# A change to a kernel

A Trainium2 kernel in raw Bass. Each change is traced through the code before it is run; then its result is given, and at the end why.

## The inputs

From the reference program:

~~~python
D_MODEL = 1024
BATCH = 1
SEQ = 256
DEPTH = 1
CONV_WIDTH = 512
CONV_K = 31
HGRN_HEADS = 4
HGRN_DK = 128
HGRN_DV = 128
HGRN_KW = HGRN_HEADS * HGRN_DK
HGRN_VW = HGRN_HEADS * HGRN_DV
CHUNK = 64
MEM_LEN = 256
XA_HEADS = 4
XA_HEAD_DIM = D_MODEL // XA_HEADS
N_GROUPS = 4
EXPERTS_PER_GROUP = 8
N_EXPERTS = N_GROUPS * EXPERTS_PER_GROUP
TOP_K = 2
D_FF = 512
EPS = 1e-6
ROUTER_BIAS_SCALE = 0.01
_COLS = (CONV_WIDTH, CONV_WIDTH, HGRN_KW, HGRN_KW, HGRN_VW, HGRN_VW, D_MODEL, D_MODEL)
IN_COLS = sum(_COLS)
SPLITS = [sum(_COLS[:i]) for i in range(1, len(_COLS))]
DEPTH_2 = 2
GRID_W = 64
CTX_LEN = 256
HEAD_DIM = 64
NA_HEADS = D_MODEL // 2 // HEAD_DIM
NA_WIN_ROWS = 8
NA_WIN_COLS = 16
DIFF_HEAD_DIM = 64
DIFF_V_DIM = 2 * DIFF_HEAD_DIM
DIFF_HEADS = D_MODEL // 2 // DIFF_V_DIM
NA_WIDTH = NA_HEADS * HEAD_DIM
DIFF_QK_WIDTH = DIFF_HEADS * 2 * DIFF_HEAD_DIM
DIFF_V_WIDTH = DIFF_HEADS * DIFF_V_DIM
ATTN_OUT_WIDTH = NA_WIDTH + DIFF_V_WIDTH
CONV_WIDTH_2 = 3
def setup_inputs(seed=0):
    out = dict(first_inputs(seed))
    for name, value in second_inputs(seed + 1).items():
        if name != "x":
            out[name + "_2"] = value
    return out
def setup_inputs(seed=0):
    import zlib
    import numpy as np
    out = dict(_drawn_inputs(seed))
    spreads = {}
    factors = {'norm_mix_g': 2.85,
     'conv_ln_b': 13.709,
     'hgrn_onorm_g': 5.743,
     'norm_xa_g': 8.0,
     'norm_mem_g': 3.864,
     'router_group_b': 64.0,
     'router_expert_b': 21.376,
     'na_rpb_2': 4.899,
     'conv_b': 8.0,
     'conv_ln_g': 8.0,
     'norm_ffn_g': 8.0}
    for name, (base, spread) in spreads.items():
        noise = np.random.default_rng([zlib.crc32(name.encode()), seed]).standard_normal(out[name].shape)
        drawn = base * np.exp(spread * noise) if base else spread * noise
        out[name] = jnp.asarray(drawn.astype(out[name].dtype))
    for name, factor in factors.items():
        out[name] = (out[name] * factor).astype(out[name].dtype)
    return out
~~~

## The kernel

This version passes the check below. Parts that the changes do not touch are left out, as marked.

~~~python
from contextlib import ExitStack
import concourse.bass as bass
from concourse import mybir
F32 = mybir.dt.float32
U32 = mybir.dt.uint32
I32 = mybir.dt.int32
F32R = mybir.dt.float32r
ALU = mybir.AluOpType
ACT = mybir.ActivationFunctionType
AX = mybir.AxisListType
P = 128
T = 256
TT = T // P
D = 1024
KC = D // P
# ... lines 16 to 20 left out
XD = D // XH
GROUPS, PER_GROUP = 4, 8
EXPERTS = GROUPS * PER_GROUP
FF = 512
PLACES = 64
# ... lines 26 to 56 left out
U_FFN[0] = U_MOE + 3 * EXPERTS
# ... lines 58 to 78 left out
def program(nc, x_in, mem, norm_mix_g, w_in, conv_w, conv_b, conv_ln_g, conv_ln_b, conv_w_out, hgrn_lb_logits,
# ... lines 80 to 84 left out
    ctx = ExitStack()
    with ctx:
        def sb(name, shape, dt=F32):
            return ctx.enter_context(nc.sbuf_tensor(name, shape, dt))
        def sem(name):
            return ctx.enter_context(nc.semaphore(name))
        with ExitStack() as between:
            x_split, w_split, d_split, h_split = (
                between.enter_context(nc.sbuf_tensor(name, shape, F32R))
                for name, shape in (("x_split", [P, 2, KC, T]), ("w_split", [P, 2, 2, 2, KC, P]), ("d_split", [P, 2, 2, D]),
                                    ("h_split", [P, 2, 2, T])))
        with ExitStack() as between:
# ... lines 97 to 102 stand in the diff
        x = sb("x", [P, TT, D])
        side = sb("side", [P, 2, TT * D])
        cx = side[:, 0, :].rearrange("p (t d) -> p t d", t=TT)
        xn = side[:, 1, :].rearrange("p (t d) -> p t d", t=TT)
        gate_b = sb("gate_b", [P, D])
        mats = sb("mats", [P, 3, P])
        desc = sb("desc", [P, PER_GROUP + 4 + KC])
        cols = sb("cols", [P, 4, P])
        means = sb("means", [P, 2, P])
        tmp = sb("tmp", [P, 512])
        eps = sb("eps", [P, 1])
# ... lines 114 to 117 left out
        router_w = sb("router_w", [P, KC, GROUPS + EXPERTS])
        router_b = sb("router_b", [P, GROUPS + EXPERTS])
        comb = sb("comb", [P, TT, EXPERTS])
# ... lines 121 to 123 left out
        small = sb("small", [P, 96])
        lbc = sb("lbc", [P, 2, CC])
        subln = sb("subln", [P, 1])
        zero = sb("zero", [P, 1])
# ... lines 128 to 131 left out
        lo = ctx.enter_context(nc.psum_tensor("lo", [P, 4, 512], F32))
        hi = ctx.enter_context(nc.psum_tensor("hi", [P, 4, 512], F32))
        ident, flip8, rot = mats[:, 0, :], mats[:, 1, :], mats[:, 2, :]
        def part(at, *shape):
            n = 1
            for s in shape:
                n *= s
            v = scratch[:, at:at + n]
            if len(shape) == 1:
                return v
            if len(shape) == 2:
                return v.rearrange("p (a b) -> p a b", a=shape[0])
            return v.rearrange("p (a b c) -> p a b c", a=shape[0], b=shape[1])
        def htpart(at, *shape):
            v = ht[:, :, :].rearrange("p a b -> p (a b)")
            n = 1
            for s in shape:
                n *= s
            v = v[:, at:at + n]
            return v if len(shape) == 1 else v.rearrange("p (a b) -> p a b", a=shape[0])
        unit_loaded = [sem(f"unit_loaded{s}") for s in range(RING)]
        unit_used = [sem(f"unit_used{s}") for s in range(RING)]
        x_loaded, mem_loaded, ctx_loaded = sem("x_loaded"), sem("mem_loaded"), sem("ctx_loaded")
        mats_loaded, rows_loaded, consts_loaded, bias_loaded = (sem(n + "_loaded") for n in ("mats", "rows", "consts", "bias"))
        gain_loaded, out_stored = sem("gain_loaded"), sem("out_stored")
        dve_chain, act_chain = sem("dve_chain"), sem("act_chain")
        set_up = sem("set_up")
        cols_turned, cols_ready = sem("cols_turned"), sem("cols_ready")
        col_math = sem("col_math")
        norm_sq, norm_std, norm_xn = sem("norm_sq"), sem("norm_std"), sem("norm_xn")
        norm_turned, norm_ready = sem("norm_turned"), sem("norm_ready")
        x_ready = sem("x_ready")
# ... lines 164 to 237 left out
        block = ctx.enter_context(nc.Block())
        cg_sig, upad, acc = part(0, CC, T), part(1024, CC, 286), part(2168, CC, T)
        qT, kT, cum = part(3192, CC, T), part(4216, CC, T), part(5240, CC, T)
        eb = [part(6264, CC, T), part(0, CC, T)]
        qk = [part(7288, CC, T), part(1024, CC, T)]
        grT = part(8312, CC, T)
        vtok = side[:, 1, 0:TT * CW].rearrange("p (t n) -> p t n", t=TT)
        gcT, grT2 = part(9336, KC, T), part(11384, KC, T)
        ST = ht[:, 0:CC, 0:T].rearrange("p h (t s) -> p h t s", t=TT)
        S01 = ht[:, CC:CC + 2, 0:T].rearrange("p a (b s) -> p a b s", b=2)
        oN = part(4216, CC, T)
        reset = gate_b[:]
        merged = side[:, 1, :].rearrange("p (c t) -> p c t", c=KC)
        LEVELS = 7
        xq, xk, xv = part(4096, KC, T), part(6144, KC, T), part(0, TT, D)
        xp, xpt, xo = part(2048, XH, TT, T), part(12 * D, 2, 2, T), part(4096, KC, T)
# ... lines 254 to 261 stand in the diff
        dn_sg, dn_h = (side[:, 1, 4 * T * a:4 * T * a + 4 * T].rearrange("p (f t) -> p f t", f=4) for a in range(2))
        mrow = [(part(13440 + P + PLACES, 2 * T), tmp[:])[m % 2] for m in range(VECTORS)]
        mrow[16] = part(12288, 2 * T)
        mbank = [hi[:, m % 4, :] for m in range(MOD_LEVELS)] + [hi[:, 1, :], lo[:, 2, :], lo[:, 3, :], lo[:, 2, :], lo[:, 2, :], lo[:, 3, :]]
        tbank = mbank[0:MOD_LEVELS] + [lo[:, 1, :]] + mbank[MOD_LEVELS + 1:]
        fold = desc[:, PER_GROUP:PER_GROUP + 4]
        moe_gain = desc[:, PER_GROUP + 4:PER_GROUP + 4 + KC]
        qe, qo, kaT, va = part(0, CC, T), part(1024, CC, T), part(2048, CC, KEYS), part(4096, 4, CW)
        qbe, qbo, kbT, vb = part(6144, CC, T), part(7168, CC, T), part(8192, CC, KEYS), part(10240, 4, CW)
        ap_, apt = part(12288, 4, KEYS), htpart(3072, 4, T)
        rawq, rawk = part(12288, CC, T), part(13312, CC, T)
        rtmp = htpart(2048, CC, T)
        dO, dsq = part(0, CC, T), part(1024, CC, T)
# ... lines 275 to 278 left out
        un = vm = merged
        mix_u = sem("mix_u")
        mix_cg, mix_q, mix_f, mix_v, mix_g, mix_gate = (sem("mix_" + n) for n in ("cg", "q", "f", "v", "g", "gate"))
        mix_fk, mix_ln_f, mix_scan, conv_step = (sem(n) for n in ("mix_fk", "mix_ln_f", "mix_scan", "conv_step"))
        rope_loaded = sem("rope_loaded")
        lev_diff, lev_exp, lev_qk, lev_s, lev_kept = (sem("lev_" + n) for n in ("diff", "exp", "qk", "s", "kept"))
        rms_sq, rms_ms, rms_std = (sem("rms_" + n) for n in ("sq", "ms", "std"))
        fm_turned, fm_copied, mix_mm, mix_math, cn_act = (sem(n) for n in ("fm_turned", "fm_copied", "mix_mm", "mix_math", "cn_act"))
        xa_q, xa_k, xa_v, xa_v1, xa_s, xa_nm, xa_e, xa_p, xa_t, xa_pt, xa_pv, xa_o = (
            sem("xa_" + n) for n in ("q", "k", "v", "v1", "s", "nm", "e", "p", "t", "pt", "pv", "o"))
        rt_mm, rt_comb, rt_flag, act_in, act_out = (sem(n) for n in ("rt_mm", "rt_comb", "rt_flag", "act_in", "act_out"))
# ... lines 290 to 296 stand in the diff
        g_half, g_sum, g_silu, u_sum, h_mul, h_hi, h_lo = (sem(n) for n in ("g_half", "g_sum", "g_silu", "u_sum", "h_mul", "h_hi", "h_lo"))
        ev_half, ev_done, sq_done, st_done, sd_done, rs_done = (sem(n) for n in ("ev_half", "ev_done", "sq_done", "st_done", "sd_done", "rs_done"))
        un_done, xn_hi, xn_lo = sem("un_done"), sem("xn_hi"), sem("xn_lo")
        xg_ready, fin_sq, out_ready = (sem(n) for n in ("xg_ready", "fin_sq", "out_ready"))
        xs_hi, xs_lo, gs_hi, gs_lo, ds_hi, ds_lo = (sem(n) for n in ("xs_hi", "xs_lo", "gs_hi", "gs_lo", "ds_hi", "ds_lo"))
        at_copied, at_rot, at_math = (sem("at_" + n) for n in ("copied", "rot", "math"))
        na_bias, na_s, na_nm, na_e, na_p, na_t, na_pt, na_pv, na_o = (
            sem("na_" + n) for n in ("bias", "s", "nm", "e", "p", "t", "pt", "pv", "o"))
        df_s, df_nm, df_e, df_p, df_t, df_pt, df_pv, df_o, df_n = (
            sem("df_" + n) for n in ("s", "nm", "e", "p", "t", "pt", "pv", "o", "n"))
        cm_half, cm_out, cm_u, cm_tap, cm_v = (sem("cm_" + n) for n in ("half", "out", "u", "tap", "v"))
        @block.sync
        def _(sp):
# ... lines 310 to 326 left out
            def mod_units(m):
                for j in range(2):
                    cols_unit(u_mod(m) + j, mod_w_2[m // NMOD], D * (m % NMOD) + 512 * j)
# ... lines 330 to 351 left out
            with sp.Fori(0, EXPERTS // 2) as i:
# ... lines 353 to 357 left out
            with sp.If(sp.value_load(overflow[0:1, 0:1], min_val=0, max_val=1)):
                with sp.Fori(0, EXPERTS) as e:
# ... lines 360 to 402 left out
        def _(pool):
            for dst, src in ((masks, k_masks), (desc[:, 0:PER_GROUP + 4], k_desc), (moe_gain, norm_ffn_g[0].rearrange("(p c) -> p c", p=P)), (scratch[:, 13440:13440 + P + PLACES], k_rank)):
# ... lines 405 to 426 left out
        def _(act):
# ... lines 428 to 430 left out
            def norm_stats(r, src, turned=0, ready=None, squares=xn):
# ... lines 432 to 434 left out
                for t in range(TT):
                    if ready:
                        act.wait_ge(ready[0], TT * ready[1] - TT + t + 1)
                    act.activation(squares[:, t, :], src[:, t, :], ACT.Square, accum_out=ss[:, t:t + 1]).then_inc(norm_sq, 1)
                    act.wait_ge(norm_sq, TT * r + t + 1)
                    act.activation(std[:, t:t + 1], ss[:, t:t + 1], ACT.Sqrt, bias=eps[:], scale=1.0 / D).then_inc(norm_std, 1)
            def norm_out(i, off, scale, shift=None):
                for c in range(4, KC):
                    act.wait_ge(norm_turned, 4 * i + c // 2 + 1)
                    act.activation(ht[:, c, off:off + T] if off is not None else merged[:, c, :], hi[:, c // 2, (c % 2) * T:(c % 2 + 1) * T], ACT.Identity,
                                   scale=scale[:, c:c + 1], bias=shift[:, c:c + 1] if shift is not None else 0.0
# ... lines 446 to 450 left out
            for at, v in vec:
                s = v.rearrange("a (c p) -> (a c) p", p=P)
                act.dma_start(rows[at:at + s.shape[0], 0, :], s).then_inc(rows_loaded, 16)
# ... lines 454 to 467 left out
            def mod_copied(m):
                wait_used(act, u_mod(m) + 1)
                act.activation(mrow[m], mbank[m], ACT.Copy).then_inc(md_copied, 1)
            def mod_cols(m):
                act.wait_ge(md_turned, m + 1)
                act.activation(mod[:, m // NMOD, m % NMOD].rearrange("p v c -> p (v c)"), tbank[m][:, 0:2 * KC], ACT.Copy).then_inc(md_cols, 1)
            for j in range(10):
                if j in (1, 2, 3, 5):
                    src, dst, fun, done = {1: (lo[:, 2:4, :], cg_sig, ACT.Sigmoid, mix_cg), 2: (lo[:, 0:2, :], qT, ACT.Silu, mix_q),
                                           3: (lo[:, 2:4, :], cum, ACT.Sigmoid, mix_f), 5: (lo[:, 2:4, :], grT, ACT.Silu, mix_g)}[j]
                    wait_used(act, u_in(j))
                    act.activation(dst, src, fun).then_inc(done, 1)
# ... lines 480 to 501 left out
            act.activation(eb[1][:, 0, :], hi[:, 1, 0:T], ACT.Sqrt, bias=eps[:], scale=1.0).then_inc(rms_std, 1)
            act.wait_ge(mix_math, 2)
            for c in range(CC):
                act.activation(acc[:, c, :], acc[:, c, :], ACT.Silu, scale=col(R_LNG + c), bias=col(R_LNB + c)).then_inc(cn_act, 1)
# ... lines 506 to 508 left out
            link(act.activation(eb[0], hi[:, 0:2, :], ACT.Ln, bias=eps[:], scale=1.0))
            act.activation(eb[0], eb[0], ACT.Exp, scale=-0.5).then_inc(rms_std, 1)
# ... lines 511 to 513 left out
            def round_up(n, w, dst, step, it=None):
# ... lines 515 to 517 left out
                act.activation(dst, w, ACT.Copy).then_inc(gs_hi, 1)
            def round_down(n, w, b, step, it=None):
# ... lines 520 to 522 left out
                act.activation(d_split[:, b, 0], w, ACT.Copy).then_inc(ds_hi, 1)
            def round_x(rows, ready=None):
                for h in range(2):
                    if ready:
                        act.wait_ge(ready, 2 * h + 2)
                    act.activation(x_split[:, 0, 4 * h:4 * h + 4], rows[:, 4 * h:4 * h + 4], ACT.Copy).then_inc(xs_hi, 1)
# ... lines 529 to 542 left out
            norm_stats(2, cx, squares=part(8192, TT, D))
# ... lines 544 to 546 left out
            act.activation(xq[:, 0:4, :], lo[:, 0:2, :], ACT.Copy).then_inc(xa_q, 1)
# ... lines 548 to 552 left out
            act.activation(xq[:, 4:8, :], lo[:, 2:4, :], ACT.Copy).then_inc(xa_q, 1)
# ... lines 554 to 557 left out
            act.activation(xv[:, :, 0:512], lo[:, 0:2, :], ACT.Copy).then_inc(xa_v, 1)
            for k in range(6, 10):
                xa_step(k)
            for h in range(XH):
                act.wait_ge(xa_nm, h + 1)
                for t in range(TT):
                    act.activation(xp[:, h, t, :], hi[:, h, t * T:t * T + T], ACT.Exp, scale=XD ** -0.5,
                                   bias=small[:, 16 + 2 * h + t:17 + 2 * h + t],
                                   accum_out=small[:, 24 + 2 * h + t:25 + 2 * h + t]).then_inc(xa_e, 1)
            for h in range(XH):
                act.wait_ge(xa_t, h + 1)
                act.activation(xpt[:, h % 2], lo[:, h % 2, :], ACT.Copy).then_inc(xa_pt, 1)
# ... lines 570 to 574 left out
            norm_out(3, 0, moe_gain)
            mod_cols(16)
            act.wait_ge(fm_turned, 1)
            act.activation(cT, hi[:, :, :], ACT.Copy).then_inc(fm_copied, 1)
            act.wait_ge(fm_copied, 1)
            act.activation(part(8192, KC, T), cT, ACT.Square).then_inc(rms_sq, 1)
            mod_copied(17)
            act.wait_ge(rms_ms, 3)
            act.activation(rstd_c, hi[:, 0, 0:T], ACT.Sqrt, bias=eps[:], scale=P / D).then_inc(rms_std, 1)
            mod_cols(17)
            act.wait_ge(act_in, 1)
# ... lines 586 to 594 stand in the diff
                act.activation(ex_sg, lo[:, 0, :], ACT.Silu).then_inc(ex_sgd, 1)
# ... lines 596 to 606 stand in the diff
                    for f in range(4):
                        act.wait_ge(dn_gu, e * 4 + (f + 1))
                        act.activation(dn_sg[:, f, :], lo[:, f, 0:T], ACT.Silu).then_inc(dn_sgd, 1)
            def round_piece(q):
                for n, _, _ in source(q):
                    wait_unit(act, n)
                if q >= SLOTS:
                    act.wait_ge(piece_done, q - SLOTS + 1)
                parts = source(q)
                for n, w, k in parts:
                    act.activation(wp[:, q % SLOTS, 0, k:k + w.shape[1], :], w, ACT.Copy).then_inc(piece_hi, 2 // len(parts))
# ... lines 618 to 620 left out
            def norm_hi(use, c, shift, dst, src):
                act.wait_ge(un_done, KC * use + c + 1)
                act.activation(dst, src, ACT.Identity, bias=shift[:, c:c + 1], scale=1.0).then_inc(xn_hi, 1)
            def hidden_hi(f, s):
                act.wait_ge(h_mul, FTILES * f + s + 1)
                act.activation(hs[:, s % 8, 0], ub[:, s % 2], ACT.Copy).then_inc(h_hi, 1)
            def up_tile(f, s):
# ... lines 628 to 631 left out
                act.activation(sg[:, s % 2], lo[:, 2 * (s % 2), T:2 * T], ACT.Copy).then_inc(g_half, 1)
# ... lines 633 to 647 left out
            def deviation(use):
# ... lines 649 to 651 left out
                act.activation(rstd_x if use else rstd_c, lo[:, 3, 0:T], ACT.Sqrt, bias=eps[:], scale=P / D).then_inc(sd_done, 1)
# ... lines 653 to 664 left out
            def ffn(f, use=None, meanwhile=None, between=None):
                for s in range(FTILES):
                    up_tile(f, s)
                    if between:
                        between(s)
# ... lines 670 to 681 left out
            norm_stats(4, x, squares=part(8192, TT, D))
            def residual_columns(s):
                if s == 3:
                    act.wait_ge(fm_turned, 2)
                    act.activation(xT, hi[:, :, :], ACT.Copy).then_inc(fm_copied, 1)
# ... lines 687 to 689 left out
                elif s == 6:
                    act.wait_ge(rms_ms, 4)
                    act.activation(rstd_x, hi[:, 0, 0:T], ACT.Sqrt, bias=eps[:], scale=P / D).then_inc(rms_std, 1)
# ... lines 693 to 703 left out
            act.activation(qe[0:HD], lo[0:HD, 0:2, :], ACT.Copy).then_inc(at_copied, 1)
            act.activation(qo[HD:P], lo[HD:P, 0:2, :], ACT.Copy).then_inc(at_copied, 1)
            wait_used(act, U_ATT + 1)
            act.activation(kaT, hi[:, :, :], ACT.Copy).then_inc(at_copied, 1)
            wait_used(act, U_ATT + 3)
            act.activation(rawq, hi[:, 0:2, :], ACT.Copy).then_inc(at_copied, 1)
            wait_used(act, U_ATT + 4)
            act.activation(rawk, lo[:, :, 0:T], ACT.Copy).then_inc(at_copied, 1)
            act.activation(kbT[:, :, T:KEYS], lo[:, :, T:KEYS], ACT.Copy).then_inc(at_copied, 1)
            wait_used(act, U_ATT + 5)
            act.activation(vb, hi[:, :, :], ACT.Copy).then_inc(at_copied, 1)
# ... lines 715 to 717 left out
            def na_exp(h):
                b = 2 * (h % 2)
                act.wait_ge(na_nm, h + 1)
                for t in range(TT):
                    act.activation(ap_[:, b + t, :], hi[:, b + t, :], ACT.Exp, scale=HD ** -0.5,
                                   bias=small[:, 48 + b + t:49 + b + t],
                                   accum_out=small[:, 52 + b + t:53 + b + t]).then_inc(na_e, 1)
            def na_copy(h):
                act.wait_ge(na_t, h + 1)
                act.activation(apt, lo[:, 0:2, :], ACT.Copy).then_inc(na_pt, 1)
# ... lines 728 to 733 left out
            for h in range(DH):
                act.wait_ge(df_nm, h + 1)
                for m in range(4):
                    act.activation(ap_[:, m, :], hi[:, m, :], ACT.Exp, scale=HD ** -0.5, bias=small[:, 48 + m:49 + m],
                                   accum_out=small[:, 52 + m:53 + m]).then_inc(df_e, 1)
                act.wait_ge(df_t, h + 1)
                act.activation(apt, lo[:, 0:2, :], ACT.Copy).then_inc(df_pt, 1)
# ... lines 741 to 743 left out
            link(act.activation(dsq, hi[:, 0:2, :], ACT.Ln, bias=eps[:], scale=1.0))
            act.activation(dsq, dsq, ACT.Exp, scale=-0.5).then_inc(rms_std, 1)
            act.activation(hs[:, 0:CC, 0, :], mergeT[:, 0:CC, :], ACT.Copy).then_inc(xs_hi, 1)
            act.wait_ge(df_n, 1)
            act.activation(hs[:, CC:KC, 0, :], mergeT[:, CC:KC, :], ACT.Copy).then_inc(xs_hi, 1)
# ... lines 749 to 759 left out
            def cm_halves(i):
# ... lines 761 to 765 left out
                act.activation(sg[:, i // 3 % 2], lo[:, i % 4, T:2 * T], ACT.Copy).then_inc(cm_half, 1)
            def cm_hidden_hi(c):
                act.wait_ge(cm_v, c + 1)
                act.activation(hs[:, c, 0], vm[:, c], ACT.Copy).then_inc(xs_hi, 1)
            for c in range(KC):
# ... lines 771 to 776 left out
                act.activation(vm[:, c], ub[:, c % 2], ACT.Copy, scale=col(R3_CONV2 + KC + c, 1, 2)).then_inc(cm_tap, 1)
# ... lines 778 to 785 left out
            def output_squares(d):
                if d:
                    act.wait_ge(fm_turned, 2 + d)
                    for t in range(TT):
                        c = (d - 1) // 2 * P
                        act.activation(cT[:, d - 1, t * P:t * P + P], lo[:, 2 * t + (d - 1) % 2, c:c + P], ACT.Square,
                                       accum_out=small[:, KC * t + d - 1:KC * t + d]).then_inc(fin_sq, 1)
# ... lines 793 to 796 left out
            act.activation(std[:], ss[:], ACT.Sqrt, bias=eps[:], scale=1.0 / D).then_inc(rms_std, 1)
        @block.tensor
        def _(pe):
            def mm(dst, lhsT, rhs, start=True, stop=True, **kw):
                return pe.matmul(dst, lhsT, rhs, start=start, stop=stop, **kw)
            def keep_busy(bank, n):
                for _ in range(n):
                    mm(bank[:, 0:3 * P], ident, mats[:].rearrange("p a n -> p (a n)"), skip_group_check=True)
            def to_features(n, dst, rhs, chunks, last=True):
# ... lines 806 to 963 left out
            def down_step(step, total, j, i, n, buf):
                pe.wait_ge(ds_lo, total)
                for k in range(2):
                    for t in range(TT):
                        for xh, wh in halves:
                            ins = mm(buf(t, j), x_split[:, xh, 2 * i + k, t * P:t * P + P], d_split[:, step % 2, wh, k * 512:k * 512 + 512],
                                     i + k + xh + wh == 0, i == 3 and k == 1 and wh == 1, skip_group_check=True)
# ... lines 971 to 1031 left out
            for t in range(TT):
                for k in range(KC):
                    ins = mm(lo[:, 0, t * 64:t * 64 + GROUPS + EXPERTS], ht_tile(k, t), router_w[:, k, :], k == 0, k == KC - 1)
# ... lines 1035 to 1043 left out
            for c in range(KC):
                ins = mm(hi[:, 0, 0:T], means[:, 1, :], part(8192, KC, T)[:, c, :], c == 0, c == KC - 1)
# ... lines 1046 to 1049 left out
            ranks, counts = lo[:, 1, 0:TT * EXPERTS].rearrange("p (t n) -> p t n", t=TT), lo[:, 1, TT * EXPERTS:(TT + 1) * EXPERTS]
# ... lines 1051 to 1056 left out
            pe.wait_ge(rms_std, 3)
            for t in range(TT):
                for h in range(2):
                    ins = mm(hi[:, 2 * t + h, :], zero[:].broadcast_to([P, P]), x[:, 0, 0:512], True, False, skip_group_check=True)
            ins.then_inc(ex_back_turned, 1)
            def gather():
                for c in range(KC):
                    for t in range(TT):
                        ins = mm(lo[:, 2 + c // 4, (c % 4) * P:(c % 4 + 1) * P], xn[:, t, c * P:c * P + P], onehot[:, t], t == 0, t == 1)
                    if c % 4 == 3:
                        ins.then_inc(ex_gathered, 1)
# ... lines 1068 to 1074 stand in the diff
            with pe.Fori(0, EXPERTS // 2) as i:
                def places(e, n, bank, lhsT, k, rhs, chunks):
                    ins = mm(lo[PLACES * e:PLACES * e + PLACES, bank, :], lhsT[:, k, PLACES * e:PLACES * e + PLACES], rhs,
                             k == 0, k == chunks - 1, tile_position=(0, PLACES * e))
                    return ins
                pe.wait_ge(ex_hg, i * 2 + 2)
                for bank in range(2):
# ... lines 1082 to 1087 stand in the diff
                        for e in range(2):
# ... lines 1089 to 1095 stand in the diff
                pe.wait_ge(ex_hd, i + 1)
                for f in range(4):
                    ins = pe.transpose(lo[:, 0, f * P:f * P + P], ex_h[:, f * P:f * P + P], ident)
                ins.then_inc(ex_turned, 1)
                pe.wait_ge(ex_weighted, i + 1)
                for t in range(TT):
                    ins = pe.transpose(lo[:, 1, t * P:t * P + P], weighted[:, t].rearrange("p e s -> p (e s)"), ident)
                ins.then_inc(ex_back_turned, 1)
                pe.wait_ge(ex_hTd, i + 1)
                pe.wait_ge(ex_hg, i * 2 + 4)
                n = U_MOE + 4
                for e in range(2):
                    wait_unit(pe, n + e, i)
                for h in range(2):
                    for k in range(4):
                        for e in range(2):
                            ins = places(e, n + e, 2 + h, ex_hT, k, as_rows(n + e)[:, k, h * 512:h * 512 + 512], 4)
# ... lines 1113 to 1118 stand in the diff
            with pe.If(pe.value_load(overflow[0:1, 0:1], min_val=0, max_val=1)):
                with pe.Fori(0, EXPERTS) as e:
                    pe.wait_ge(dn_loaded, e * 48 + 32)
                    for f in range(4):
                        for j in range(2):
                            w = dn_w[:, j, :].rearrange("p (k n) -> p k n", k=KC)
                            for k in range(KC):
                                ins = mm(lo[:, f, j * T:j * T + T], w[:, k, f * P:f * P + P], ht_all(k), k == 0, k == KC - 1)
                        ins.then_inc(dn_gu, 1)
                    w = dn_w[:, 0, :].rearrange("p (k n) -> p k n", k=4)
                    pe.wait_ge(dn_loaded, e * 48 + 48)
# ... lines 1130 to 1136 left out
            def step(q, dst, k, n, rhs):
                ins = mm(dst, wp[:, q % SLOTS, 0, k, :], rhs[:, k].rearrange("p a t -> p (a t)"), k == 0, False, skip_group_check=True)
                if k < len(freed(q)):
                    ins.then_inc(unit_used[freed(q)[k] % RING], 1)
                ins = mm(dst[:, 0:T], wp[:, q % SLOTS, 1, k, :], rhs[:, k, 0], False, k == n - 1, skip_group_check=True)
# ... lines 1142 to 1170 left out
            def squared(use, d):
# ... lines 1172 to 1174 left out
                mm(lo[:, 3, 0:T], means[:, 1, :], sq[:, d % 2], d == 0, d == KC - 1, skip_group_check=True).then_inc(st_done, 1)
# ... lines 1176 to 1215 left out
            def ffn(f, use, before, stats, between=None):
                for s in range(FTILES):
                    up_tile(f, s, use, before)
                    if between:
                        between(s)
# ... lines 1221 to 1278 left out
            def turn(h, rows_of, ready, done):
# ... lines 1280 to 1284 left out
                ins.then_inc(done, 1)
# ... lines 1286 to 1346 left out
        def _(dve):
            link = Link(dve, dve_chain)
            tt, ts, stt = dve.tensor_tensor, dve.tensor_scalar, dve.scalar_tensor_tensor
# ... lines 1350 to 1354 left out
            def norm_rows(r, src):
                for t in range(TT):
# ... lines 1357 to 1360 left out
                    ts(dst, rows_in, rstd[:, t:t + 1], None, ALU.mult).then_inc(norm_xn, 1)
            def norm(i, r, src, off, scale, shift=None, meanwhile=None):
# ... lines 1363 to 1365 left out
                for c in range(4):
# ... lines 1367 to 1369 left out
                    if shift is None:
                        ins = ts(dst, ps, scale[:, c:c + 1], None, ALU.mult)
                    else:
                        ins = ts(dst, ps, scale[:, c:c + 1], shift[:, c:c + 1], ALU.mult, ALU.add)
# ... lines 1374 to 1392 left out
            tt(small[:, 0:CC], col(R_LB, CC), col(R_LB + CC, CC), ALU.subtract).then_inc(cols_ready, 1)
# ... lines 1394 to 1396 left out
            link(ts(lbc[:, 1, :], lbc[:, 0, :], -1.0, 1.0, ALU.mult, ALU.add))
# ... lines 1398 to 1401 left out
            for c in range(CC):
                link(ts(qk[0][:, c, :], cum[:, c, :], lbc[:, 1, c:c + 1], lbc[:, 0, c:c + 1], ALU.mult, ALU.add))
            ts(kT, qk[0], -1.0, 1.0, ALU.mult, ALU.add).then_inc(mix_fk, 1)
# ... lines 1405 to 1411 left out
            for c in range(CC):
                ts(acc[:, c, :], upad[:, c, 0:T], col(R2_TAPS + c, 1, 1), col(R_CONVB + c), ALU.mult, ALU.add).then_inc(conv_step, 1)
            with dve.Fori(1, TAPS) as j:
                for c in range(CC):
                    dve.wait_ge(conv_step, j * CC + (c + 1 - CC))
                    stt(acc[:, c, :], upad[:, c, bass.ds(j, T)], cols[:, 1, bass.ds(j * CC + c, 1)], acc[:, c, :], ALU.mult, ALU.add
# ... lines 1418 to 1423 left out
            def diff(v):
                e = eb[v % 2]
                if v <= LEVELS:
                    c, o, half = halves(cum, v), halves(e, v), 1 << (v - 1)
                    edge = c[:, :, 0, half - 1:half].broadcast_to([P, CC * T // (2 * half), half])
                    link(tt(o[:, :, 0, :], edge, c[:, :, 0, :], ALU.subtract))
                    if v < LEVELS:
                        ins = tt(o[:, :, 1, :], c[:, :, 1, :], edge, ALU.subtract)
                    else:
                        ins = dve.tensor_copy(o[:, :, 1, :], c[:, :, 1, :])
                else:
                    def chunk(a, k):
                        return a[:, :, CHUNK * k:CHUNK * k + CHUNK]
                    def last(k):
                        return cum[:, :, CHUNK * k + CHUNK - 1:CHUNK * k + CHUNK]
                    both = small[:, 60:64].unsqueeze(2)
                    link(tt(both, last(0), last(1), ALU.add))
                    link(tt(chunk(e, 0), both.broadcast_to([P, CC, CHUNK]), chunk(cum, 0), ALU.subtract))
                    link(tt(chunk(e, 1), last(1).broadcast_to([P, CC, CHUNK]), chunk(cum, 1), ALU.subtract))
                    link(dve.tensor_copy(chunk(e, 2), chunk(cum, 2)))
                    ins = tt(chunk(e, 3), chunk(cum, 3), last(2).broadcast_to([P, CC, CHUNK]), ALU.add)
                ins.then_inc(lev_diff, 1)
                dve.wait_ge(lev_diff, v)
            def keep(v):
                dve.wait_ge(lev_s, v + 1)
                ps = lo[:, 2 * (v % 2):2 * (v % 2) + 2, :].rearrange("p a (b t s) -> p (a b) t s", b=2, t=TT)
                dve.copy_predicated(ST, masks[:, v, :].bitcast(U32).unsqueeze(1).unsqueeze(1).broadcast_to([P, CC, TT, P]), ps).then_inc(lev_kept, 1)
# ... lines 1451 to 1473 left out
            tt(acc, acc, hi[:, 0, 0:T].unsqueeze(1).broadcast_to([P, CC, T]), ALU.subtract).then_inc(mix_math, 1)
# ... lines 1475 to 1477 left out
            tt(acc, acc, eb[1][:, 1, :].unsqueeze(1).broadcast_to([P, CC, T]), ALU.mult).then_inc(mix_math, 1)
# ... lines 1479 to 1481 left out
            stt(oN, oN, col(R_ONORM), grT, ALU.mult, ALU.mult).then_inc(mix_math, 1)
# ... lines 1483 to 1490 left out
            def rest_up(w, dst, hi_half, step):
                dve.wait_ge(gs_hi, step)
                tt(dst, w, hi_half.bitcast(F32), ALU.subtract).then_inc(gs_lo, 1)
            def rest_down(w, b, step):
                dve.wait_ge(ds_hi, step)
                tt(d_split[:, b, 1], w, d_split[:, b, 0].bitcast(F32), ALU.subtract).then_inc(ds_lo, 1)
            def rest_x(rows, use):
                for h in range(2):
                    dve.wait_ge(xs_hi, 2 * use + h + 1)
                    half = slice(4 * h, 4 * h + 4)
                    tt(x_split[:, 1, half], rows[:, half], x_split[:, 0, half].bitcast(F32), ALU.subtract).then_inc(xs_lo, 1)
# ... lines 1502 to 1534 left out
            for h in range(XH):
# ... lines 1536 to 1538 left out
                ts(nm, mx, -XD ** -0.5, None, ALU.mult).then_inc(xa_nm, 1)
# ... lines 1540 to 1542 left out
            for h in range(XH):
# ... lines 1544 to 1546 left out
                for t in range(TT):
                    ts(xp[:, h, t, :], xp[:, h, t, :], r[:, t:t + 1], None, ALU.mult).then_inc(xa_p, 1)
# ... lines 1549 to 1558 left out
            lgs = lo[:, 0, 0:128].rearrange("p (t n) -> p t n", t=TT)[:, :, 0:GROUPS + EXPERTS]
            link(tt(lg, lgs, router_b[:].unsqueeze(1).broadcast_to([P, TT, GROUPS + EXPERTS]), ALU.add))
# ... lines 1561 to 1564 left out
            ghot, shifted, gexp = part(4184, TT, GROUPS), part(4192, TT, GROUPS), part(4200, TT, GROUPS)
            inside, hot1, hot2, rest = (part(4208 + 16 * k, TT, PER_GROUP) for k in range(4))
            both, prod = part(4272, TT, PER_GROUP), part(4288, TT, PER_GROUP * GROUPS)
            def first_best(dst, v, best, n):
                link(tt(dst, v, best.broadcast_to([P, TT, n]), ALU.is_equal))
                link(tt(dst, dst, desc[:, PER_GROUP - n:PER_GROUP].unsqueeze(1).broadcast_to([P, TT, n]), ALU.mult))
                link(dve.tensor_reduce(pick, dst, AX.X, ALU.max))
                link(tt(dst, dst, pick.broadcast_to([P, TT, n]), ALU.is_equal))
            link(dve.tensor_reduce(gmax, groups, AX.X, ALU.max))
            tt(shifted, groups, gmax.broadcast_to([P, TT, GROUPS]), ALU.subtract).then_inc(act_in, 1)
            first_best(ghot, groups, gmax, GROUPS)
            prod4 = prod.rearrange("p t (g j) -> p t g j", g=GROUPS)
            for t in range(TT):
                link(tt(prod4[:, t], experts[:, t], ghot[:, t].unsqueeze(2).broadcast_to([P, GROUPS, PER_GROUP]), ALU.mult))
# ... lines 1579 to 1581 left out
            link(stt(rest, hot1, -3.0e38, inside, ALU.mult, ALU.add))
            link(dve.tensor_reduce(m2, rest, AX.X, ALU.max))
            first_best(hot2, rest, m2, PER_GROUP)
            tt(small[:, 32:34].unsqueeze(2), m2, m1, ALU.subtract).then_inc(act_in, 1)
# ... lines 1586 to 1589 left out
            link(ts(small[:, 36:38], small[:, 34:36], 1.0, None, ALU.add))
# ... lines 1591 to 1594 left out
            link(tt(hot1, hot1, w1.broadcast_to([P, TT, PER_GROUP]), ALU.mult))
            link(tt(hot2, hot2, w2.broadcast_to([P, TT, PER_GROUP]), ALU.mult))
            link(tt(both, hot1, hot2, ALU.add))
            comb4 = comb[:, :, :].rearrange("p t (g j) -> p t g j", g=GROUPS)
            for t in range(TT):
                ins = tt(comb4[:, t], ghot[:, t].unsqueeze(2).broadcast_to([P, GROUPS, PER_GROUP]),
                         both[:, t].unsqueeze(1).broadcast_to([P, GROUPS, PER_GROUP]), ALU.mult)
# ... lines 1602 to 1604 left out
            ts(chosen, comb[:, :, :], 0.0, float(CW), ALU.is_gt, ALU.mult).then_inc(rt_comb, 1)
            link(dve.memset(place, -1.0))
            dve.wait_ge(rt_mm, 2)
            ranks = lo[:, 1, 0:TT * EXPERTS].rearrange("p (t n) -> p t n", t=TT)
            link(stt(count, ranks, 1.0, chosen, ALU.add, ALU.mult))
            link(ts(place[:, :, 0:EXPERTS], count, 1.0 / CW, -1.0, ALU.mult, ALU.add))
            link(dve.tensor_reduce(small[:, 80:81], lo[:, 1, TT * EXPERTS:(TT + 1) * EXPERTS], AX.X, ALU.max))
            ts(small[:, 81:82], small[:, 80:81], float(PLACES), None, ALU.is_gt).then_inc(rt_flag, 1)
            dve.wait_ge(rt_flag, 1)
            dve.tensor_copy(overflow[:], small[:, 81:82]).then_inc(rt_flag, 1)
            numbers4 = numbers.unsqueeze(1).unsqueeze(1).broadcast_to([P, TT, 2, PLACES])
            def one_hots(at):
                tt(onehot, numbers4, place[:, :, at].unsqueeze(3).broadcast_to([P, TT, 2, PLACES]), ALU.is_equal).then_inc(ex_onehot, 1)
            def gathered(i=None):
                for j in range(2):
                    dve.wait_ge(ex_gathered, j + 1 if i is None else i * 2 + (j + 3))
                    tt(hg[:, 4 * j:4 * j + 4, :], lo[:, 2 + j, :].rearrange("p (c s) -> p c s", c=4),
                       moe_gain[:, 4 * j:4 * j + 4].unsqueeze(2).broadcast_to([P, 4, 2 * PLACES]), ALU.mult).then_inc(ex_hg, 1)
# ... lines 1623 to 1632 left out
            for l in range(2):
                for m in (2, 8):
                    link(ts(mod[:, l, m], mod[:, l, m], 0.5, None, ALU.mult))
            uses = [(0, 0, 1, 1), (0, 0, 1, 0), (0, 1, 4, 0), (0, 1, 4, 1), (0, 2, 7, 0), (1, 0, 1, 0), (1, 1, 4, 0), (1, 2, 7, 0)]
            for k, (l, j, m, v) in enumerate(uses):
                ins = stt(mod_scale[:, k, :], mod[:, l, m, v, :], 1.0, col(R_NG2 + (3 * l + j) * KC, KC), ALU.add, ALU.mult)
            ins.then_inc(md_scales, 1)
            with dve.Fori(0, EXPERTS // 2) as i:
                dve.wait_ge(ex_onehot, i + 1)
                dve.wait_ge(ex_back_turned, i + 1)
                tt(weighted, onehot, comb[:, :, bass.ds(i * 2, 2)].unsqueeze(3).broadcast_to([P, TT, 2, PLACES]), ALU.mult).then_inc(ex_weighted, 1)
                dve.wait_ge(ex_weighted, i + 1)
                one_hots(bass.ds(i * 2 + 2, 2))
                for e in range(2):
                    wait_used(dve, U_MOE + 2 + e, i)
                dve.wait_ge(ex_sgd, i + 1)
# ... lines 1649 to 1654 stand in the diff
            dve.wait_ge(moe_done, 1)
            with dve.If(dve.value_load(overflow[0:1, 0:1], min_val=0, max_val=1)):
                ts(chosen, place[:, :, 0:EXPERTS], float(PLACES), None, ALU.is_ge).then_inc(rt_flag, 1)
                dve.wait_ge(rt_flag, 3)
                tt(comb[:, :, :], comb[:, :, :], chosen, ALU.mult).then_inc(dn_added, 1)
                with dve.Fori(0, EXPERTS) as e:
                    for f in range(4):
                        dve.wait_ge(dn_sgd, e * 4 + (f + 1))
                        tt(dn_h[:, f, :], dn_sg[:, f, :], lo[:, f, T:2 * T], ALU.mult).then_inc(dn_hd, 1)
                    dve.wait_ge(dn_down, e + 1)
                    dve.wait_ge(dn_added, e + 1)
                    for t in range(TT):
                        for h in range(2):
                            xr = x[:, t, h * 512:h * 512 + 512]
                            ins = stt(xr, hi[:, 2 * t + h, :], comb[:, t, bass.ds(e, 1)], xr, ALU.mult, ALU.add)
                    ins.then_inc(dn_added, 1)
                dve.wait_ge(dn_added, EXPERTS + 1)
            tt(small[:, 83:84], eps[:], eps[:], ALU.add).then_inc(x_ready, TT)
            def rest_piece(q):
                dve.wait_ge(piece_hi, 2 * q + 2)
                parts = source(q)
                for n, w, k in parts:
                    tt(wp[:, q % SLOTS, 1, k:k + w.shape[1], :], w, wp[:, q % SLOTS, 0, k:k + w.shape[1], :].bitcast(F32), ALU.subtract
# ... lines 1678 to 1681 left out
            def scaled(dst, src, c, scale, rstd_of_all):
                stt(dst, src[:, c], scale[:, c:c + 1], rstd_of_all, ALU.mult, ALU.mult).then_inc(un_done, 1)
            def norm_lo(use, c, shift):
                dve.wait_ge(xn_hi, KC * use + c + 1)
                stt(xs[:, c, 1], un[:, c], shift[:, c:c + 1], xs[:, c, 0].bitcast(F32), ALU.add, ALU.subtract).then_inc(xn_lo, 1)
# ... lines 1687 to 1690 left out
            def normed(use, src, scale, shift, rstd_of_all, meanwhile=()):
                for c in range(KC + 1):
                    if c < KC:
                        scaled(un[:, c], src, c, scale, rstd_of_all)
# ... lines 1695 to 1698 left out
            def hidden_lo(f, s):
                dve.wait_ge(h_hi, FTILES * f + s + 1)
                tt(hs[:, s % 8, 1], ub[:, s % 2], hs[:, s % 8, 0].bitcast(F32), ALU.subtract).then_inc(h_lo, 1)
# ... lines 1702 to 1717 left out
            def added(q, e, d, dst, g, late):
                dve.wait_ge(piece_done, q + d + 1)
                stt(dst[:, d], hi[:, d % 4, 0:T], g[:, d:d + 1], dst[:, d], ALU.mult, ALU.add).then_inc(ev_half, 1)
# ... lines 1721 to 1723 left out
                stt(dst[:, d], hi[:, d % 4, T:2 * T], g[:, d:d + 1], dst[:, d], ALU.mult, ALU.add).then_inc(ev_done, 1)
                if late:
                    rest_next(q + d)
            def ffn(f, dst, g, meanwhile=None, between=None):
                for s in range(FTILES):
                    up_tile(f, s)
                    if between:
                        between(s)
# ... lines 1732 to 1745 left out
            for t in range(TT):
                ins = stt(x[:, t, :], x[:, t, :], rstd[:, t:t + 1], gate_b[:], ALU.mult, ALU.mult).then_inc(xg_ready, 1)
# ... lines 1748 to 1770 left out
            tt(bias, bias, window.unsqueeze(1).broadcast_to([P, 2 * NAH, T]), ALU.add).then_inc(na_bias, 1)
            cosb, sinb = (a.unsqueeze(1).broadcast_to([P, CC, T]) for a in (cos, sin))
# ... lines 1773 to 1787 left out
            link(tt(lam, small[:, 42:43], small[:, 43:44], ALU.subtract))
            link(ts(lam, lam, LAM_INIT, None, ALU.add))
            def na_max(h):
# ... lines 1791 to 1793 left out
                ts(small[:, 48 + b:50 + b], small[:, 56 + b:58 + b], -HD ** -0.5, None, ALU.mult).then_inc(na_nm, 1)
# ... lines 1795 to 1797 left out
            def df_max(h):
                dve.wait_ge(df_s, h + 1)
                link(dve.tensor_reduce(small[:, 56:60], hi[:, :, :], AX.X, ALU.max))
                ts(small[:, 48:52], small[:, 56:60], -HD ** -0.5, None, ALU.mult).then_inc(df_nm, 1)
# ... lines 1802 to 1804 left out
            def na_weights(h):
# ... lines 1806 to 1808 left out
                for t in range(TT):
                    ts(ap_[:, b + t, :], ap_[:, b + t, :], small[:, 76 + b + t:77 + b + t], None, ALU.mult).then_inc(na_p, 1)
# ... lines 1811 to 1822 left out
            for h in range(DH):
# ... lines 1824 to 1826 left out
                link(ts(r[:, 2:4], r[:, 2:4], lam, None, ALU.mult))
                for t in range(TT):
                    link(ts(ap_[:, 2 + t, :], ap_[:, 2 + t, :], r[:, 2 + t:3 + t], None, ALU.mult))
                    stt(ap_[:, t, :], ap_[:, t, :], r[:, t:t + 1], ap_[:, 2 + t, :], ALU.mult, ALU.subtract).then_inc(df_p, 1)
# ... lines 1831 to 1837 left out
            stt(mergeT[:, CC:KC, :], dO, subln[:], dsq, ALU.mult, ALU.mult).then_inc(df_n, 1)
            dve.wait_ge(xs_hi, 7)
            tt(hs[:, 0:CC, 1, :], mergeT[:, 0:CC, :], hs[:, 0:CC, 0, :].bitcast(F32), ALU.subtract).then_inc(xs_lo, 1)
            dve.wait_ge(xs_hi, 8)
            tt(hs[:, CC:KC, 1, :], mergeT[:, CC:KC, :], hs[:, CC:KC, 0, :].bitcast(F32), ALU.subtract).then_inc(xs_lo, 1)
# ... lines 1843 to 1857 left out
            def cm_hidden_lo(c):
                dve.wait_ge(xs_hi, 6 + 2 + c + 1)
                tt(hs[:, c, 1], vm[:, c], hs[:, c, 0].bitcast(F32), ALU.subtract).then_inc(xs_lo, 1)
            for c in range(KC):
# ... lines 1862 to 1875 left out
                link(stt(vm[:, c, 1:T], ub[:, c % 2, 0:T - 1], taps[0], vm[:, c, 1:T], ALU.mult, ALU.add))
                link(stt(vm[:, c, 0:T - 1], ub[:, c % 2, 1:T], taps[2], vm[:, c, 0:T - 1], ALU.mult, ALU.add))
# ... lines 1878 to 1894 left out
            for t in range(TT):
                dst, gain = (v.rearrange("p (j b n) -> p b j n", b=2, n=P) for v in (xn[:, t, :], gate_b[:]))
                for b in range(2):
                    ps = lo[:, 2 * t + b, :].rearrange("p (j n) -> p j n", n=P)
                    stt(dst[:, b], ps, rstd[:, t:t + 1], gain[:, b], ALU.mult, ALU.mult).then_inc(out_ready, 1)
# ... lines 1900 to 1959 left out
~~~

## The check

Each version is built for the chip and then run in the instruction-level simulator with its race detector on. The run must end, and the outputs must be finite and agree with the reference within bounds. A version can fail by a data race, a semaphore race, a deadlock, NaN or inf, wrong values, a read of memory that it has not written, or a refusal by the build. The simulator fills memory that was never written with NaN and refuses most reads of bytes that still belong to an earlier tile.

## Change 1, to the kernel above

~~~diff
--- before.py
+++ after.py
@@ -97,6 +97,11 @@
             xs, wp, hs = (
                 between.enter_context(nc.sbuf_tensor(name, shape, F32R))
                 for name, shape in (("xs", [P, KC, 2, T]), ("wp", [P, SLOTS, 2, KC, P]), ("hs", [P, 8, 2, T])))
+        with ExitStack() as between:
+            _, _, back_r, _, y_split = (
+                between.enter_context(nc.sbuf_tensor(name, shape, F32R))
+                for name, shape in (("until_ht", [P, KC, 2, T]), ("until_back", [P, 1536]), ("back_r", [P, T]), ("until_y", [P, 3328]),
+                                    ("y_split", [P, 2, D])))
         ht = sb("ht", [P, KC, KEYS])
         scratch = sb("scratch", [P, SCRATCH])
         ring = sb("ring", [P, RING, UNIT])
@@ -254,8 +259,8 @@
         sg, ub, sq = part(12288, 2, T), part(12800, 2, T), part(13312, 2, T)
         rstd_x, rstd_c = part(13824, T), part(14080, T)
         lg = part(4096, TT, GROUPS + EXPERTS)
-        hg, onehot, weighted, back = part(0, KC, 2 * PLACES), part(1024, TT, 2, PLACES), part(1280, TT, 2, PLACES), part(1536, T)
-        ex_sg, ex_h, ex_hT, ex_y = part(2048, FF), part(2560, FF), part(3072, 4, 2 * PLACES), part(5120, D)
+        hg, onehot, weighted = part(0, KC, 2 * PLACES), part(1024, TT, 2, PLACES), part(1280, TT, 2, PLACES)
+        ex_sg, ex_h, ex_hT, summed = part(2048, FF), part(2560, FF), part(3072, 4, 2 * PLACES), part(7168, T)
         place, chosen, count = part(4608, TT, EXPERTS + 2), part(4736, TT, EXPERTS), part(4800, TT, EXPERTS)
         before_me, numbers = part(13440, P), part(13440 + P, PLACES)
         dn_w = part(0, 2, UNIT)
@@ -290,7 +295,8 @@
         ex_onehot, ex_weighted, ex_gathered, ex_hg, ex_sgd, ex_hd, ex_turned, ex_hTd, ex_back_turned, ex_back, ex_yd, ex_done = (
             sem("ex_" + n) for n in ("onehot", "weighted", "gathered", "hg", "sg", "h", "turned", "hT", "back_turned", "back", "y", "done"))
         dn_loaded, dn_gu, dn_sgd, dn_hd, dn_down, dn_added = (sem("dn_" + n) for n in ("loaded", "gu", "sg", "h", "down", "added"))
-        moe_done = sem("moe_done")
+        moe_done, ex_wcol, ex_ylo = sem("moe_done"), sem("ex_wcol"), sem("ex_ylo")
+        wcol = small[:, 84:85]
         md_copied, md_turned, md_cols, md_scales = (sem("md_" + n) for n in ("copied", "turned", "cols", "scales"))
         ffn_gu, ffn_dn = sem("ffn_gu"), sem("ffn_dn")
         piece_hi, piece_lo, piece_done = (sem("piece_" + n) for n in ("hi", "lo", "done"))
@@ -586,9 +592,10 @@
             act.activation(part(4200, TT, GROUPS), part(4192, TT, GROUPS), ACT.Exp).then_inc(act_out, 1)
             act.wait_ge(act_in, 2)
             act.activation(small[:, 34:36], small[:, 32:34], ACT.Exp).then_inc(act_out, 1)
-            for h in range(2):
-                act.activation(ex_y[:, h * 512:h * 512 + 512], zero[:].broadcast_to([P, 512]), ACT.Copy).then_inc(ex_yd, 1)
-            act.activation(back, zero[:].broadcast_to([P, T]), ACT.Copy).then_inc(ex_back, 1)
+            for part_of, done in ((0, ex_yd), (1, ex_ylo)):
+                for h in range(2):
+                    act.activation(y_split[:, part_of, h * 512:h * 512 + 512], zero[:].broadcast_to([P, 512]), ACT.Copy).then_inc(done, 1)
+            act.activation(back_r[:], zero[:].broadcast_to([P, T]), ACT.Copy).then_inc(ex_back, 1)
             with act.Fori(0, EXPERTS // 2) as i:
                 for e in range(2):
                     wait_used(act, U_MOE + e, i)
@@ -596,11 +603,13 @@
                 act.wait_ge(ex_turned, i + 1)
                 act.activation(ex_hT, lo[:, 0, :], ACT.Copy).then_inc(ex_hTd, 1)
                 act.wait_ge(ex_back_turned, i + 2)
-                act.activation(back, lo[:, 1, 0:T], ACT.Copy).then_inc(ex_back, 1)
+                act.wait_ge(ex_ylo, i * 2 + 2)
+                act.activation(summed, lo[:, 1, 0:T], ACT.Copy, accum_out=wcol).then_inc(ex_wcol, 1)
                 for e in range(2):
                     wait_used(act, U_MOE + 4 + e, i)
+                act.wait_ge(ex_wcol, i + 1)
                 for h in range(2):
-                    act.activation(ex_y[:, h * 512:h * 512 + 512], lo[:, 2 + h, :], ACT.Copy).then_inc(ex_yd, 1)
+                    act.activation(y_split[:, 0, h * 512:h * 512 + 512], lo[:, 2 + h, :], ACT.Copy, scale=wcol).then_inc(ex_yd, 1)
             act.wait_ge(rt_flag, 2)
             with act.If(act.value_load(overflow[0:1, 0:1], min_val=0, max_val=1)):
                 with act.Fori(0, EXPERTS) as e:
@@ -1068,7 +1077,9 @@
             def scatter(last):
                 for t in range(TT):
                     for h in range(2):
-                        ins = mm(hi[:, 2 * t + h, :], back[:, t * P:t * P + P], ex_y[:, h * 512:h * 512 + 512], False, last, skip_group_check=True)
+                        for a in range(2):
+                            ins = mm(hi[:, 2 * t + h, :], back_r[:, t * P:t * P + P], y_split[:, a, h * 512:h * 512 + 512], False, last and a == 1,
+                                     skip_group_check=True)
                 return ins
             pe.wait_ge(ex_onehot, 1)
             gather()
@@ -1082,6 +1093,7 @@
                     n = U_MOE + 2 * bank
                     if bank == 1:
                         pe.wait_ge(ex_back, i + 1)
+                        pe.wait_ge(ex_yd, i * 2 + 2)
                     for e in range(2):
                         wait_unit(pe, n + e, i)
                     for k in range(KC):
@@ -1089,7 +1101,7 @@
                             ins = places(e, n + e, bank, hg, k, as_cols(n + e)[:, k, :], KC)
                             if k == KC - 1:
                                 ins.then_inc(unit_used[(n + e) % RING], 1)
-                pe.wait_ge(ex_yd, i * 2 + 2)
+                pe.wait_ge(ex_ylo, i * 2 + 2)
                 scatter(False)
                 pe.wait_ge(ex_onehot, i + 2)
                 gather()
@@ -1113,6 +1125,7 @@
                             if h == 1 and k == 3:
                                 ins.then_inc(unit_used[(n + e) % RING], 1)
             pe.wait_ge(ex_yd, EXPERTS + 2)
+            pe.wait_ge(ex_ylo, EXPERTS + 2)
             pe.wait_ge(ex_back, EXPERTS // 2 + 1)
             scatter(True).then_inc(ex_done, 1)
             pe.wait_ge(rt_flag, 2)
@@ -1649,6 +1662,12 @@
                 tt(ex_h.rearrange("q (f p) -> q p f", f=4), ex_sg.rearrange("q (p f) -> q p f", f=4), lo[:, 1, :].rearrange("q (p f) -> q p f", f=4), ALU.mult
                    ).then_inc(ex_hd, 1)
                 gathered(i)
+                dve.wait_ge(ex_back_turned, i + 2)
+                ts(back_r[:], lo[:, 1, 0:T], 0.0, None, ALU.is_gt).then_inc(ex_back, 1)
+                for h in range(2):
+                    dve.wait_ge(ex_yd, i * 2 + (h + 3))
+                    y_hi, y_lo = (y_split[:, a, h * 512:h * 512 + 512] for a in range(2))
+                    stt(y_lo, lo[:, 2 + h, :], wcol, y_hi.bitcast(F32), ALU.mult, ALU.subtract).then_inc(ex_ylo, 1)
             dve.wait_ge(ex_done, 1)
             x2 = x[:, :, :].rearrange("p t (h n) -> p (t h) n", h=2)
             tt(x2, x2, hi[:, :, :], ALU.add).then_inc(moe_done, 1)
~~~

### Trace

1. The hunks in diff order.
 - Allocation: a third `between` block overlays F32R names `back_r` [P,256] and `y_split` [P,2,1024] on `scratch`.
 - Names: `back` and `ex_y` go, and `summed` = part(7168, T) comes.
 - Semaphores: `ex_wcol` and `ex_ylo` are added, with `wcol` = small[:, 84:85].
 - ACT before the loop: four zero writes to `y_split` and one to `back_r`.
 - ACT loop: waits on `ex_ylo`, reads `lo[:, 1, 0:T]` into `summed` with accumulator `wcol`, then scales the hi half of y.
 - PE: `scatter` issues two F32R matmuls per bank. A wait on `ex_yd` moves before bank 1, and waits on `ex_ylo` are added in and after the loop.
 - DVE loop end: `back_r` from `lo[:, 1, 0:T]`, and the low half of y from `lo[:, 2 + h, :]`.

2. Addresses, in 4-byte words from the start of `ht`. `until_ht` is 8*2*256 = 4096 words. `ht` is [P, KC, KEYS], and `xs`, of the same 4096 words, already overlays it, so scratch starts at 4096 if KEYS is 512 (`kbT[:, :, T:KEYS]` is paired with `lo[:, :, T:KEYS]`, a 512-word bank). Then `back_r` is scratch 1536..1792. 1792 + 3328 = 5120, so `y_split` is scratch 5120..7168 and `summed` is 7168..7424. `place`, `chosen` and `count` end below 5120. No overlap appears inside the loop.

3. Who held 6144..7424 before? `xk` = part(6144, KC, T), whose printed use is cross attention. ACT has passed `xa_nm`, `xa_t` and later waits by then. `dn_w` covers 0..8192 for the fallback, and `mrow` and `before_me` lie above 12288. Nothing printed holds live data there. Closed on the printed lines.

4. Values. The transposed `weighted` has a slot per partition and a token per column, with at most one nonzero per slot. `accum_out=wcol` therefore gives the slot's weight and `is_gt 0.0` gives an exact 0/1 in F32R. An empty slot gives wcol 0 and y 0. hi = round(y*w) and lo = y*w - hi, so 0/1 times (hi + lo) equals the old product closely. The start matmul on `hi` is fp32 with start True, and the later ones accumulate. Arithmetic holds.

5. Operands. `ACT.Copy, scale=` with a per-partition column also stands in `vm[:, c]`. The `stt` has one PSUM tensor input, one SBUF tensor input and a pointer scalar, all from partition 0. The Trainium skill's PSUM page forbids only two PSUM tensor inputs to a VectorE instruction. Both matmul operands are F32R and were written under F32R names. Legal.

6. Counts at i=0. ACT leaves ex_yd=2, ex_ylo=2, ex_back=1. PE at bank 1 needs ex_back 1 and ex_yd 2, then ex_ylo 2, and scatters zeros. PE raises ex_back_turned to 2. ACT needs ex_back_turned 2 and ex_ylo 2, and raises ex_wcol to 1 and ex_yd to 3 and 4. DVE needs ex_back_turned 2, raises ex_back to 2, then waits for ex_yd 3 and 4 and raises ex_ylo to 3 and 4.
 At i=7 PE needs ex_back 8, ex_yd 16, ex_ylo 16; seven trips have given 1+7, 2+14, 2+14. After i=15 PE needs ex_yd 34, ex_ylo 34, ex_back 17, which are 2+32, 2+32, 1+16. Exact.

7. Can the DVE tail deadlock? It waits for ex_yd of trip i, which needs PE's down product, which needs `ex_hTd` and ex_hg 2i+4. `gathered(i)` has already raised the latter. The next `one_hots` comes later, but PE needs only ex_onehot i+2 in trip i, raised at the head of that trip. No cycle.

8. Reuse of `y_split` and `back_r`. ACT writes the hi half after `wait_used` for the down units, which PE raises after scatter of the same trip. TensorE matmuls complete in program order by the skill's TensorE page, so the scatter reads are done. The lo half follows ex_yd. `back_r` is written after ex_back_turned i+2, also behind the scatter. DVE's reads of `y_hi` and `wcol` from trip i-1 are closed by ACT's `act.wait_ge(ex_ylo, i * 2 + 2)`.

9. Shared counters. ex_back and ex_ylo are raised by ACT first and DVE later. DVE's first rise of ex_back follows ex_back_turned 2, after PE has passed its wait for 1. Its first rise of ex_ylo follows ex_yd 3, after PE's wait for 2. No semaphore race.

10. PSUM against PE. Bank 1 is overwritten by the next trip's up product after ex_back (DVE's read done) and ex_yd (which follows ex_wcol, ACT's read done). Banks 2 and 3 are overwritten by `gather` after ex_ylo. Closed.

11. PSUM between ACT and DVE. For banks 2 and 3, DVE's h=0 read waits for ex_yd 2i+3, so ACT is at bank 3 while DVE is at bank 2; h=1 waits for 2i+4. Closed.
 For bank 1, is ACT's read ordered with DVE's? ACT: `act.wait_ge(ex_back_turned, i + 2)`, `act.wait_ge(ex_ylo, i * 2 + 2)`, then `act.activation(summed, lo[:, 1, 0:T], ...)`. DVE: `dve.wait_ge(ex_back_turned, i + 2)`, then `ts(back_r[:], lo[:, 1, 0:T], ...)`. The ex_ylo value is from the previous trip. DVE does not wait for ex_wcol before this read, and ACT does not wait for this trip's ex_back. Both reads start from one increment and touch the same bank on all four quadrants.

12. Do they meet in time? After ex_hd, DVE runs two 512-wide products in `gathered`, while PE transposes and ACT copies `ex_hT`. Both engines then reach bank 1 close to ex_back_turned, and nothing keeps them apart. The PSUM page states that ScalarE read with VectorE read on one bank and quadrant collides and returns wrong data. The old code had ACT alone read this transposed result. `norm_out` on ACT takes banks 2 and 3, and the DVE half has chunks 0 to 3, which fits keeping the engines on separate banks.

13. Weighing. Addresses, counts, values and buffer reuse close. The one open place is the unordered pair of reads of `lo` bank 1 in each of the 16 trips. It is a bank conflict if the check counts two reads, which the printed lines do not settle. The forecast is a PSUM bank conflict, with considerable room for a pass if only pairs with a write are reported.

Verdict before the run: it fails with a data race (chance of passing: 50 in 100).

### Result

The version failed with a data race.

~~~text
PsumBankConflict: PSUM bank conflict (core 0): Activation READ(lo) and the earlier DVE READ(lo) both use PSUM bank 1, partitions 0-31, and nothing orders them: the earlier instruction is DVE instruction #368 and engine Activation is only synchronized with DVE instructions through #365.
Prior Instruction I-14123 : DVE TensorScalarPtr wait:S[ex_back_turned]>=R[DVE_tmp_14120] out=[dt.float32r@back_r_set:[[256, 128], [1, 256]]] in=[dt.float32@lo_set+512:[[2048, 128], [1, 256]], 0] op0=AluOpType.is_gt reverse0=False op1=AluOpType.bypass reverse1=False apply_transpose=False is_tensor_scalar_addr=False is_scalar_tensor_tensor=False is_tensor_tensor_scan=False negate_second_output=False  update:S[ex_back]++1
Current Instruction I-1034 : ACT Activation wait:S[ex_ylo]>=R[Activation_tmp_1031] out=[dt.float32@scratch_set+7168:[[14336, 128], [1, 256]], dt.float32@small_set+84:[[96, 128], [1, 1]]] in=[dt.float32@lo_set+512:[[2048, 128], [1, 256]], 0, 1, 0] func=ActivationFunctionType.Copy  update:S[ex_wcol]++1
~~~

## Trying a fix

Step 11 found it: ACT's `summed` read of `lo` bank 1 and DVE's `back_r` read, #368, are unordered; Activation knows DVE only through #365. DVE must wait for `ex_wcol`, which ACT's read raises; `ex_ylo` already orders DVE's read before ACT's next one.

~~~diff
--- before.py
+++ after.py
@@ -1664,4 +1664,5 @@
                 gathered(i)
                 dve.wait_ge(ex_back_turned, i + 2)
+                dve.wait_ge(ex_wcol, i + 1)
                 ts(back_r[:], lo[:, 1, 0:T], 0.0, None, ALU.is_gt).then_inc(ex_back, 1)
                 for h in range(2):
~~~

DVE now reads bank 1 only after ACT's read completes. ACT raises `ex_wcol` once per trip, needing only `ex_back_turned` i+2 and the earlier trip's `ex_ylo` 2i+2, so the new wait closes no cycle. ACT's next rise follows DVE's `ex_ylo`, after this wait. Banks 2 and 3 are ordered by `ex_yd`. The remaining risk is a fault hidden behind the first, in values or in left-out users of the new scratch words. Chance of passing: 87 in 100.

The patched version passed the check.

The pass confirms the build, the order of the two bank 1 reads and the outputs in the simulator; the patched version was not run on a chip. The patch cures the fault and gives up only the overlap of those two reads. The kept wait on `ex_back_turned` is now implied. "needing only" is false: ACT also passes waits such as `act.wait_ge(ex_turned, i + 1)`, and at i=0 the `ex_ylo` count of 2 comes from ACT's zero writes, not from an "earlier trip".

## Why change 1 failed

The deciding rule is the Trainium skill's PSUM page: ScalarE and VectorE may not access one bank and quadrant at once, reads against reads included. By that page a chip is harmed too, when the reads overlap: error 1004 and wrong data.

Before the change ACT alone read the transposed result in bank 1. In the loop DVE's read of that bank was of the up product, and `ex_hd` closed it before PE's transposes.

The trace in hindsight. The forecast was right. Step 11 decided it, and step 12 cited the collision rule, yet step 13 left open whether two reads count; the message settles that they do.

Two wordings are false. Step 11 says "The ex_ylo value is from the previous trip"; at i=0 the value 2 comes from ACT's own zero writes before the loop. Step 5 says the PSUM page "forbids only two PSUM tensor inputs"; the same page also restricts the dtypes that VectorE may write to PSUM. Neither changed the finding.

The counts in step 6 hold on recount, and the patched version's pass agrees with them. Step 2 took KEYS as 512 by inference, and step 3 rested partly on left-out lines.

To carry over. When a change gives a second engine a read of a PSUM result, look for a wait that orders the two readers with each other. A shared wait on the producer does not do so, and reads by ScalarE and VectorE of one bank and quadrant collide when they overlap in time.
